# A change to a kernel

A Trainium2 kernel in raw Bass. Each change is traced through the code before it is run; then its result is given, and at the end why.

## The inputs

From the reference program:

~~~python
D_MODEL = 1024
BATCH = 1
SEQ = 512
DEPTH = 2
CTX_LEN = 256
GRID_W = 64
HEAD_DIM = 64
ROPE_BASE = 10000.0
EPS = 1e-6
NEG_INF = -1e30
GDN_HEADS = D_MODEL // 128
GDN_DIM = 64
GDN_CHUNK = 64
SHORT_CONV = 3
DIFF_HEADS = D_MODEL // 256
DIFF_DIM = 64
DIFF_VDIM = 2 * DIFF_DIM
Q_BLOCK = 128
SWA_HEADS = D_MODEL // 128
SWA_KV_HEADS = 2
SWA_GROUP = SWA_HEADS // SWA_KV_HEADS
SWA_WINDOW = 128
SWA_BLOCK = 128
HY_CH = D_MODEL // 2
HY_ORDER = 2
HY_BANDS = 16
HY_EMB = 1 + 2 * HY_BANDS
HY_HID = 64
HY_MIN_DECAY = math.log(1e-2) / 1.5
HY_MAX_DECAY = math.log(1e-2) / 0.3
D_FF = ((8 * D_MODEL // 3 + 127) // 128) * 128
FFN_CONV = 3
N_MOD = 6
AB_SPLITS = (3 * GDN_HEADS * GDN_DIM, GDN_HEADS * GDN_DIM, 2 * GDN_HEADS, 2 * GDN_HEADS,
             DIFF_HEADS * 2 * DIFF_DIM, DIFF_HEADS * 2 * DIFF_DIM, DIFF_HEADS * DIFF_VDIM)
AB_OUT = GDN_HEADS * GDN_DIM + DIFF_HEADS * DIFF_VDIM
CD_OUT = SWA_HEADS * HEAD_DIM + HY_CH
~~~

The reference program's inputs, by name, type and shape:

~~~text
x: float32 [1, 512, 1024]
c: float32 [1, 1024]
ctx: float32 [1, 256, 1024]
c_ctx: float32 [1024]
w_mod: float32 [2, 1024, 6144]
b_mod: float32 [2, 6144]
norm_g: float32 [2, 4, 1024]
ffn_w_up: float32 [2, 1024, 5632]
ffn_conv: float32 [2, 3, 5632]
ffn_w_down: float32 [2, 2816, 1024]
ab_w_in: float32 [1, 1024, 3616]
ab_w_out: float32 [1, 1024, 1024]
gdn_conv: float32 [1, 3, 1536]
gdn_a_log: float32 [1, 2, 8]
gdn_dt_bias: float32 [1, 2, 8]
gdn_norm_g: float32 [1, 64]
diff_lambda: float32 [1, 4, 64]
diff_norm_g: float32 [1, 128]
cd_w_in: float32 [1, 1024, 2304]
cd_w_out: float32 [1, 1024, 1024]
swa_sink: float32 [1, 8]
hy_conv: float32 [1, 3, 1536]
hy_w1: float32 [1, 33, 64]
hy_b1: float32 [1, 64]
hy_w2: float32 [1, 64, 64]
hy_b2: float32 [1, 64]
hy_w3: float32 [1, 64, 2048]
hy_freq: float32 [1, 2, 64]
hy_bias: float32 [1, 2, 512]
~~~

## The kernel

This version passes the check below. Parts that the changes do not touch are left out, as marked.

~~~python
import math
from contextlib import ExitStack
import numpy as np
import concourse.bass as bass
from concourse import mybir
F32 = mybir.dt.float32
ALU = mybir.AluOpType
ACT = mybir.ActivationFunctionType
AX = mybir.AxisListType
D = 1024
KT = D // 128
N_X, N_Z = 512, 256
N_ALL = N_X + N_Z
TX, TZ = N_X // 128, N_Z // 128
TT = TX + TZ
D_FF = 2816
FT = D_FF // 128
# ... lines 18 to 28 left out
RING = 4
# ... lines 30 to 42 left out
    def put(name, a, rows=128):
# ... lines 44 to 102 left out
class Core:
# ... lines 104 to 106 left out
        self.mem = ctx.enter_context(nc.sbuf_tensor("mem", [128, 53200], F32))
        self.ps = ctx.enter_context(nc.psum_tensor("banks", [128, 8, 512], F32))
# ... lines 109 to 113 left out
        self.rows = self.mem[:, self.at - TT * D:self.at]
# ... lines 115 to 119 left out
        self.gates = self.room(4 * D).rearrange("p (v u d) -> p v u d", v=2, u=2)
        self.ht = self.room(KT * N_ALL)
        self.ring = self.room(RING * SLOT)
        self.small = self.room(12 * 96 + 16)
        self.arena = self.mem[:, self.at:53200]
# ... lines 125 to 134 left out
    def plan(self, name, views):
        self.range_of[name] = (len(self.loads), len(self.loads) + len(views))
        self.loads += views
# ... lines 138 to 140 left out
    def issue(self, sp, stage, freed, ahead=RING, earlier=None):
# ... lines 142 to 150 left out
    def stream(self, sp, stage, ahead=RING):
        hi = self.range_of[stage][1]
        for n in range(self.issued, min(hi + ahead, self.range_of["cd_out"][0] if hi < self.range_of["cd_out"][1] else len(self.loads))):
            if n - RING in self.used:
                sp.wait_ge(*self.used[n - RING])
            src = self.loads[n]
            sp.dma_start(self.slot(n, src.shape[1], src.shape[2]), src).then_inc(self.slot_in[n % RING], 16)
            self.issued = n + 1
# ... lines 159 to 199 left out
class Modulation:
    LOADS = 6 * 4
    def __init__(self, c, l):
        self.c, self.l = c, l
        o = c.arena_size - 3072
        self.mod, self.bias = c.arena[:, o:o + 1536], c.arena[:, o + 1536:o + 3072]
        self.gain = c.small[:, 0:512]
        self.weights = c.arena[:, o - 2048:o].rearrange("p (k n) -> p k n", k=2)
# ... lines 208 to 239 left out
    def drain(self, i, bank):
        c = self.c
        for g in range(4):
            p = slice(32 * g, 32 * g + 2)
            last = c.nc.vector.tensor_tensor(self.mod[p, 256 * i:256 * i + 256], c.ps[p, bank, 0:256],
                                             self.bias[p, 256 * i:256 * i + 256], ALU.add)
        return last
def ht_view(c):
    return c.ht.rearrange("p (k t) -> p k t", k=KT)
def token_tile(c, t):
    return c.x[:, t, :] if t < TX else c.z[:, t - TX, :]
def plan_all(c):
    a = c.a
    ktiles = lambda w: w.rearrange("(k p) n -> p k n", p=128)
    chunks = lambda w, n=256: [ktiles(w)[:, :, i:i + n] for i in range(0, w.shape[1], n)]
    down = lambda w: [ktiles(w)[:, h * 11:(h + 1) * 11, i:i + 128] for i in range(0, D, 128) for h in range(2)]
    by_pairs = lambda w, parts: [ktiles(w)[:, 11 * h + lo:11 * h + hi, i:i + 256]
                                 for i in range(0, D, 256) for lo, hi in parts for h in range(2)]
    def up(w):
        both = chunks(w, 128)
        return [both[i] for n in range(FT) for i in (n, FT + n)]
# ... lines 261 to 267 stand in the diff
    c.plan("ab_out", chunks(a["ab_w_out"][0]))
    c.plan("up0", up(a["ffn_w_up"][0]))
    c.plan("down0x", by_pairs(a["ffn_w_down"][0], FirstDownPairs.PARTS) * 2)
    c.plan("down0", down(a["ffn_w_down"][0]))
    c.plan("swa_q", chunks(cd[:, 0:512], 128))
    c.plan("hy_in", chunks(cd[:, 768:2304], 128))
    c.plan("swa_k", chunks(cd[:, 512:640], 128))
    c.plan("swa_v", chunks(cd[:, 640:768], 128))
    c.plan("cd_out", chunks(a["cd_w_out"][0]))
    c.plan("up1", up(a["ffn_w_up"][1]))
    c.plan("down1", by_pairs(a["ffn_w_down"][1], DownPairs.PARTS) * 2)
# ... lines 279 to 288 left out
def outc(c):
    return c.arena[:, 0:KT * N_ALL].rearrange("p (k t) -> p k t", k=KT)
def diff_buffers(c):
    o = KT * N_ALL
    qk = c.arena[:, o:o + 8 * N_ALL].rearrange("p (k t) -> p k t", k=8)
    v = c.arena[:, o + 8 * N_ALL:o + 8 * N_ALL + TT * 512].rearrange("p (t e) -> p t e", t=TT)
    return qk, v, o + 8 * N_ALL + TT * 512
def diff_attention(c):
    nc = c.nc
    st, sem = stage(c)
    qk, v, o = diff_buffers(c)
    out = outc(c)
    prob = c.arena[:, o:o + 6 * N_ALL].rearrange("p (b s m) -> p b s m", b=3, s=2)
    o += 6 * N_ALL
    turned = c.arena[:, o:o + 2 * N_ALL].rearrange("p (b m) -> p b m", b=2)
# ... lines 304 to 322 left out
    with st, nc.Block() as block:
# ... lines 324 to 389 left out
        def _(act):
# ... lines 391 to 398 left out
            def turned_copy(u):
# ... lines 400 to 403 left out
                nc.scalar.activation(turned[:, u % 2, N_X:N_ALL], turn[:, N_X:N_ALL], ACT.Copy).then_inc(turned_sb, 1)
# ... lines 405 to 484 left out
def gdn_projections(c):
    nc = c.nc
    st, sem = stage(c)
# ... lines 488 to 490 left out
    n_pairs, n_conv, n_norm = 8, 6, 4
# ... lines 492 to 498 left out
    with st, nc.Block() as block:
        names = ("strassen", "copied", "whole", "weights_joined", "tokens_joined", "drained", "convolved", "finished", "squared",
                 "summed", "kept", "logged", "rooted", "normed", "gate_done", "dve_chain", "gain_in")
        (strassen, copied, whole, weights_joined, tokens_joined, drained, convolved, finished, squared, summed, kept, logged,
# ... lines 503 to 513 left out
        def _(pe):
# ... lines 515 to 521 left out
            for i in range(n_pairs):
                w1, w2 = fast.weights(i, 0), fast.weights(i, 1)
                s1, s2, s4 = fast.sums(i)
                def times(name, weights, tokens):
                    q = 7 * i + fast.ORDER.index(name) - len(fast.bank_order)
                    if q >= 0:
# ... lines 528 to 530 left out
                        else:
                            pe.wait_ge(whole, 7 * of + fast.FREED[owner])
# ... lines 533 to 553 left out
        def _(act):
            f = nc.scalar.activation
            def middle(i, part):
                n = 2 * i + part
                act.wait_ge(whole, 7 * i + 6 + part)
                if i:
                    act.wait_ge(convolved, n - 1)
                f(qkv[:, n, :], raw(i, part), ACT.Identity, scale=gdn_tap(c, 1, n)).then_inc(drained, 1)
# ... lines 562 to 569 left out
            def open_gate(i):
                for part in range(2):
                    act.wait_ge(whole, 7 * i + 6 + part)
                    f(raw(i, part), raw(i, part), ACT.Silu).then_inc(gate_done, 1)
            for i in range(n_pairs):
# ... lines 575 to 580 left out
                f(raw(i, 0)[:, 0:fast.half], fast.out(i, "p1"), ACT.Copy).then_inc(copied, 1)
# ... lines 582 to 599 left out
        def _(dve):
            v = nc.vector
            link = chain(dve, dve_chain)
            def join_tokens():
                v.tensor_tensor(fast.t1, fast.b12, fast.b11, ALU.subtract).then_inc(tokens_joined, 1)
                dve.wait_ge(tokens_joined, 1)
                v.tensor_tensor(fast.t2, fast.b22, fast.t1, ALU.subtract).then_inc(tokens_joined, 1)
# ... lines 607 to 610 left out
            def join_weights(i):
                w1, w2 = fast.weights(i, 0), fast.weights(i, 1)
                s1, s2, s4 = fast.sums(i)
                for part in range(2):
                    c.arrived(dve, lo + 2 * i + part)
                v.tensor_tensor(s1, w2[:, 0:4], w2[:, 4:8], ALU.add).then_inc(weights_joined, 1)
                dve.wait_ge(weights_joined, 4 * i + 1)
                v.tensor_tensor(s2, s1, w1[:, 0:4], ALU.subtract).then_inc(weights_joined, 1)
                v.tensor_tensor(w2[:, 0:4], w1[:, 0:4], w2[:, 0:4], ALU.subtract).then_inc(weights_joined, 1)
                dve.wait_ge(weights_joined, 4 * i + 2)
                v.tensor_tensor(s4, w1[:, 4:8], s2, ALU.subtract).then_inc(weights_joined, 1)
# ... lines 622 to 624 left out
            def add_up(i, to, one, name):
                dve.wait_ge(strassen, 7 * i + fast.ORDER.index(name) + 1)
                v.tensor_tensor(to, one, fast.out(i, name), ALU.add).then_inc(whole, 1)
# ... lines 628 to 630 left out
            for i in range(n_pairs):
# ... lines 632 to 636 left out
                if 0 < i <= n_conv:
                    for n in (2 * (i - 1), 2 * (i - 1) + 1):
                        dve.wait_ge(drained, n + 1)
                        tile = raw(i - 1, n % 2)
                        convolve(c, link, qkv[:, n, :], tile, tile[:, N_X:N_ALL], N_Z, lambda t: gdn_tap(c, t, n)).then_inc(convolved, 1)
# ... lines 642 to 649 left out
                dve.wait_ge(whole, 7 * i + 1)
                add_up(i, second[0], first[1], "p7")
                dve.wait_ge(whole, 7 * i + 3)
# ... lines 653 to 656 left out
                dve.wait_ge(whole, 7 * i + 5)
# ... lines 658 to 672 left out
    st, sem = stage(c)
# ... lines 674 to 676 left out
    bank = lambda g, what: c.ps[:, 4 * (g % 2) + what, :]
# ... lines 678 to 738 left out
        self.kd, self.Y, self.S, self.T, self.X, self.D = (take(2) for _ in range(6))
# ... lines 740 to 744 left out
    st, sem = stage(c)
# ... lines 746 to 752 left out
    rows = lambda name, s: small(c, name)[:, 8 * s:8 * s + 8].unsqueeze(2).to_broadcast([128, 8, 64])
# ... lines 754 to 1134 left out
    st, sem = stage(c)
# ... lines 1136 to 1181 left out
def mix_and_up_programs(c, l, z, name, src, sem):
# ... lines 1183 to 1187 left out
    unit_banks, turn_banks = ((0, 1, 2, 3), ((4, 5), (6, 7))) if z else ((0, 2, 4, 6), ((1, 3), (5, 7)))
    out_lo, up_lo = c.range_of[name][0], c.range_of[f"up{l}"][0]
    ht = ht_view(c)
# ... lines 1191 to 1198 left out
    early, late = ((0, N_X), (N_X, N_ALL)) if z else ((0, 256), (256, N_X))
# ... lines 1200 to 1203 left out
    norm_rooted, scaled, turned, act_norm, dve_norm = (sem(n) for n in ("norm_rooted", "scaled", "turned",
                                                                      "act_norm", "dve_norm"))
    act_chain, up_product, drained, convolved, gated, done, dve_chain = \
        (sem(n) for n in ("act_chain", "up_product", "drained", "convolved", "gated", "done", "dve_chain"))
    strassen, copied, whole, weights_joined, tokens_joined, hidden_joined = \
        (sem(n) for n in ("strassen", "copied", "whole", "weights_joined", "tokens_joined", "hidden_joined"))
# ... lines 1210 to 1213 left out
    def tensor(pe):
# ... lines 1215 to 1224 left out
        def turn(i):
            pe.wait_ge(scaled, i + 1)
            if i >= 2:
                pe.wait_ge(act_norm, i - 1)
                pe.wait_ge(dve_norm, i - 1)
# ... lines 1230 to 1246 left out
        for i in range(last_pair):
            pe.wait_ge(act_norm, i + 1)
            pe.wait_ge(dve_norm, i + 1)
# ... lines 1250 to 1255 left out
        pe.wait_ge(act_norm, len(tiles))
        pe.wait_ge(dve_norm, len(tiles))
        for n in range(begun):
            for half in range(2):
                up(n, half, late).then_inc(up_product, 1)
        for n in range(begun, FT):
# ... lines 1262 to 1264 left out
            def times(name, weights, tokens):
                q = 7 * i + fast.ORDER.index(name)
                if q >= 8:
# ... lines 1268 to 1270 left out
                    else:
                        pe.wait_ge(whole, 7 * of + fast.FREED[owner])
# ... lines 1273 to 1292 left out
    def scalar(act):
        f = nc.scalar.activation
        square_link, link = chain(act, squared), chain(act, act_chain)
        def keep(n):
# ... lines 1297 to 1300 left out
            f(y[:, t % 4, 256 * j:256 * j + 256], c.ps[:, unit_banks[n % 4], 0:256], ACT.Copy).then_inc(act_out, 1)
# ... lines 1302 to 1312 left out
        def modulate(i):
# ... lines 1314 to 1318 left out
            last.then_inc(act_norm, 1)
# ... lines 1320 to 1335 left out
        def middle(n, half):
            act.wait_ge(whole, 7 * (n - begun) + 6 + half)
# ... lines 1338 to 1342 left out
            f(dst[:, 0:n_all], fast.raw(n, half), ACT.Identity, scale=middle_tap(n, half)).then_inc(drained, 1)
        for n in range(begun):
            for half in range(2):
# ... lines 1346 to 1350 left out
                f(dst[:, 0:N_X], c.ps[:, bank, :], ACT.Identity, scale=middle_tap(n, half)).then_inc(drained, 1)
                if z:
                    f(dst[:, N_X:n_all], c.ps[:, bank + 1, 0:z], ACT.Identity,
                      scale=middle_tap(n, half)).then_inc(drained, 1)
                if half == 0 and n:
                    gate(n - 1)
        for n in range(begun, FT):
# ... lines 1358 to 1361 left out
            f(fast.raw(n, 0)[:, 0:fast.half], fast.out(i, "p1"), ACT.Copy).then_inc(copied, 1)
# ... lines 1363 to 1366 left out
    def vector(dve, between):
# ... lines 1368 to 1392 left out
        def modulate(i):
# ... lines 1394 to 1399 left out
            last.then_inc(dve_norm, 1)
# ... lines 1401 to 1418 left out
        def join_tokens():
            dve.wait_ge(act_norm, len(tiles))
            dve.wait_ge(dve_norm, len(tiles))
            v.tensor_tensor(fast.t1, fast.b12, fast.b11, ALU.subtract).then_inc(tokens_joined, 1)
            dve.wait_ge(tokens_joined, 1)
            v.tensor_tensor(fast.t2, fast.b22, fast.t1, ALU.subtract).then_inc(tokens_joined, 1)
            dve.wait_ge(tokens_joined, 2)
            v.tensor_tensor(fast.t4, fast.b21, fast.t2, ALU.subtract).then_inc(tokens_joined, 1)
# ... lines 1427 to 1429 left out
        def join_weights(n):
            i = n - begun
            s1, s2, s4 = fast.sums(n)
            a11, a12 = fast.weights(n, 0)[:, 0:4, :], fast.weights(n, 0)[:, 4:8, :]
            a21, a22 = fast.weights(n, 1)[:, 0:4, :], fast.weights(n, 1)[:, 4:8, :]
            for half in range(2):
                c.arrived(dve, up_lo + 2 * n + half)
            v.tensor_tensor(s1, a21, a22, ALU.add).then_inc(weights_joined, 1)
            dve.wait_ge(weights_joined, 4 * i + 1)
            v.tensor_tensor(s2, s1, a11, ALU.subtract).then_inc(weights_joined, 1)
            v.tensor_tensor(a21, a11, a21, ALU.subtract).then_inc(weights_joined, 1)
            dve.wait_ge(weights_joined, 4 * i + 2)
            v.tensor_tensor(s4, a12, s2, ALU.subtract).then_inc(weights_joined, 1)
        def add_up(i, to, one, name):
            dve.wait_ge(strassen, 7 * i + fast.ORDER.index(name) + 1)
            v.tensor_tensor(to, one, fast.out(i, name), ALU.add).then_inc(whole, 1)
        def convolve_pair(n, half):
            dve.wait_ge(drained, per * 2 * begun + 2 * (n - begun) + half + 1)
# ... lines 1448 to 1463 left out
        for n in range(begun):
# ... lines 1465 to 1467 left out
            for half in range(2):
                dve.wait_ge(drained, per * (2 * n + half + 1))
# ... lines 1470 to 1474 left out
        for n in range(begun, FT):
# ... lines 1476 to 1486 left out
            dve.wait_ge(whole, 7 * i + 1)
            add_up(i, value_rows[0], gate_rows[1], "p7")
            dve.wait_ge(whole, 7 * i + 3)
            add_up(i, value_rows[1], value_rows[0], "p5")
            add_up(i, gate_rows[1], gate_rows[1], "p5")
            dve.wait_ge(whole, 7 * i + 5)
# ... lines 1493 to 1500 left out
    def gathered(pe):
        pe.wait_ge(whole, 7 * (FT - begun))
# ... lines 1503 to 1508 left out
    st, sem = stage(c)
# ... lines 1510 to 1523 left out
class FastPairs:
    ORDER = ("p1", "p2", "p6", "p5", "p7", "p3", "p4")
    FREED = {"p6": 1, "p2": 2, "p7": 3, "p5": 5, "p3": 6, "p4": 7}
    def __init__(self, c, lo, n_all, sums_of_tokens, bank_order, ht=None):
        self.c, self.lo, self.bank_order = c, lo, bank_order
        self.half = h = n_all // 2
        ht = ht_view(c) if ht is None else ht
# ... lines 1531 to 1542 left out
class PairFeatures(FastPairs):
    def __init__(self, c, sem, lo, n_pairs, n_rope, ht, n_all, token_sums, places, dst, raw, work, turn_banks, taps=None):
        FastPairs.__init__(self, c, lo, n_all, (token_sums[0], token_sums[1], token_sums[3]), places, ht)
        self.t3 = token_sums[2][:, 0:4 * self.half].rearrange("p (k t) -> p k t", k=4)
        self.n_pairs, self.n_rope, self.n_all, self.dst, self.raw, self.taps = n_pairs, n_rope, n_all, dst, raw, taps
        self.turn_banks = turn_banks
        self.turned_cos, self.turned_sin = (work[:, 1024 * i:1024 * i + 1024].rearrange("p (b t) -> p b t", b=2) for i in range(2))
        names = ("features_strassen", "features_copied", "features_whole", "features_weights", "features_tokens", "features_drained",
                 "features_convolved", "features_rotated", "features_done", "features_chain")
        (self.strassen, self.copied, self.whole, self.weights_joined, self.tokens_joined, self.drained, self.convolved,
         self.rotated, self.done, self.dve_chain) = (sem(n) for n in names)
        for n in range(2 * n_pairs):
            c.used[lo + n] = (self.strassen, 7 * (n // 2) + 7)
    def times(self, pe, i, name, weights, tokens):
        q = 7 * i + self.ORDER.index(name) - len(self.bank_order)
        if q >= 0:
# ... lines 1559 to 1561 left out
            else:
                pe.wait_ge(self.whole, 7 * of + self.FREED[owner])
# ... lines 1564 to 1566 left out
    def rotate(self, pe, n):
        pe.wait_ge(self.whole, 7 * (n // 2) + 6 + n % 2)
        behind = len(set(self.turn_banks))
        if n >= behind:
            pe.wait_ge(self.done, n - behind + 1)
        self.c.nc.tensor.matmul(self.c.ps[:, self.turn_banks[n % 2], :], self.c.tab["rot"], self.dst(n)[:, 0:N_X],
                                start=True, stop=True).then_inc(self.rotated, 1)
    def tensor(self, pe, between):
        for i in range(self.n_pairs):
            w1, w2 = self.weights(i, 0), self.weights(i, 1)
            s1, s2, s4 = self.sums(i)
            for part in range(2):
                self.c.arrived(pe, self.lo + 2 * i + part)
            self.times(pe, i, "p1", w1[:, 0:4], self.b11)
            if 0 < i <= self.n_rope:
                self.rotate(pe, 2 * i - 2)
            self.times(pe, i, "p2", w1[:, 4:8], self.b21)
            if 0 < i <= self.n_rope:
                self.rotate(pe, 2 * i - 1)
            pe.wait_ge(self.tokens_joined, 2)
            pe.wait_ge(self.weights_joined, 4 * i + 2)
            self.times(pe, i, "p6", s2, self.t2)
            between(pe, i, -1)
            self.times(pe, i, "p5", s1, self.t1)
            between(pe, i, 0)
            pe.wait_ge(self.tokens_joined, 4)
            pe.wait_ge(self.weights_joined, 4 * i + 4)
            self.times(pe, i, "p7", w2[:, 0:4], self.t3)
# ... lines 1595 to 1603 stand in the diff
        if n >= 2:
            act.wait_ge(self.convolved, n - 1)
        self.c.nc.scalar.activation(self.dst(2 * i + n % 2), self.raw(2 * i + n % 2), ACT.Identity,
                                    scale=self.taps(1, n)).then_inc(self.drained, 1)
    def scalar(self, act, between):
        for i in range(self.n_pairs + 1):
            if i > self.n_rope:
                for part in range(2):
                    self.middle(act, 2 * (i - 1 - self.n_rope) + part)
            if i < self.n_pairs:
                act.wait_ge(self.strassen, 7 * i + 1)
                self.c.nc.scalar.activation(self.raw(2 * i)[:, 0:self.half], self.out(i, "p1"), ACT.Copy).then_inc(self.copied, 1)
                between(act, i)
    def join_tokens(self, dve, n):
        v = self.c.nc.vector
        if n:
            dve.wait_ge(self.tokens_joined, n if n < 3 else 2)
        to, one, other = ((self.t1, self.b12, self.b11), (self.t2, self.b22, self.t1), (self.t3, self.b22, self.b12),
                          (self.t4, self.b21, self.t2))[n]
        v.tensor_tensor(to, one, other, ALU.subtract).then_inc(self.tokens_joined, 1)
    def join_weights(self, dve, i):
        v = self.c.nc.vector
        w1, w2 = self.weights(i, 0), self.weights(i, 1)
        s1, s2, s4 = self.sums(i)
        for part in range(2):
            self.c.arrived(dve, self.lo + 2 * i + part)
        v.tensor_tensor(s1, w2[:, 0:4], w2[:, 4:8], ALU.add).then_inc(self.weights_joined, 1)
        dve.wait_ge(self.weights_joined, 4 * i + 1)
        v.tensor_tensor(s2, s1, w1[:, 0:4], ALU.subtract).then_inc(self.weights_joined, 1)
        v.tensor_tensor(w2[:, 0:4], w1[:, 0:4], w2[:, 0:4], ALU.subtract).then_inc(self.weights_joined, 1)
        dve.wait_ge(self.weights_joined, 4 * i + 2)
        v.tensor_tensor(s4, w1[:, 4:8], s2, ALU.subtract).then_inc(self.weights_joined, 1)
    def add_up(self, dve, i, late):
        h = self.half
        (x11, x12), (x21, x22) = ([self.raw(2 * i + part)[:, at:at + h] for at in (0, h)] for part in range(2))
        def add(to, one, name):
            dve.wait_ge(self.strassen, 7 * i + self.ORDER.index(name) + 1)
            self.c.nc.vector.tensor_tensor(to, one, self.out(i, name), ALU.add).then_inc(self.whole, 1)
        if not late:
# ... lines 1643 to 1646 left out
        dve.wait_ge(self.whole, 7 * i + 1)
        add(x21, x12, "p7")
        dve.wait_ge(self.whole, 7 * i + 3)
        add(x22, x21, "p5")
        add(x12, x12, "p5")
        dve.wait_ge(self.whole, 7 * i + 5)
        add(x12, x12, "p3")
        add(x21, x21, "p4")
    def turn_rows(self, dve, link, n):
        c, v = self.c, self.c.nc.vector
        dve.wait_ge(self.whole, 7 * (n // 2) + 6 + n % 2)
# ... lines 1658 to 1662 left out
    def convolve_row(self, dve, link, n):
        i = self.n_rope + n // 2
        dve.wait_ge(self.drained, n + 1)
# ... lines 1666 to 1755 left out
class RowChain:
    def __init__(self, c, sem, n_chunks, ht=None, y=None):
        self.c, self.ht = c, ht
# ... lines 1759 to 1764 left out
        (self.squared, self.summed, self.rooted, self.inverted, self.gated, self.added, self.norm_squared, self.norm_rooted,
         self.norm_inverted, self.scaled, self.turned, self.act_norm, self.dve_norm) = (sem(n) for n in names)
# ... lines 1767 to 1798 left out
    def turn(self, pe, i, banks, depth=1):
        c = self.c
        pe.wait_ge(self.scaled, i + 1)
        if i >= depth:
            pe.wait_ge(self.act_norm, i - depth + 1)
            pe.wait_ge(self.dve_norm, i - depth + 1)
# ... lines 1805 to 1808 left out
    def modulate_act(self, act, i, banks):
# ... lines 1810 to 1815 left out
        last.then_inc(self.act_norm, 1)
    def modulate_dve(self, dve, i, banks):
# ... lines 1818 to 1824 left out
        last.then_inc(self.dve_norm, 1)
class Down:
    CHUNKS, BANKS = 8, 4
    def __init__(self, c, sem, rows, side, pairs):
        self.c, self.rows, self.side, self.pairs = c, rows, side, pairs
# ... lines 1830 to 1850 left out
    def keep_act(self, act, n):
        j, t = self.units[n]
        act.wait_ge(self.product, n + 1)
        self.c.nc.scalar.activation(self.rows.y[:, t, 128 * j:128 * j + 128], self.c.ps[:, n % self.BANKS, 0:128],
                                    ACT.Copy).then_inc(self.act_out, 1)
    def keep_dve(self, dve, n):
# ... lines 1857 to 1860 left out
        if n % 8 == 7:
            self.pairs.drain(dve, 4 + n // 8)
# ... lines 1863 to 1868 left out
class DownPairs:
    PARTS = ((0, 6), (6, 11))
    ORDER = ("p1", "p2", "p6", "p5", "p7", "p3", "p4")
    FREED = {"p6": 1, "p2": 2, "p7": 3, "p5": 5, "p3": 6, "p4": 7}
    STEPS, PER_GROUP, LOADS = 8, 4, "down1"
    def __init__(self, c, sem, rows):
        self.c, self.rows, self.n_parts = c, rows, len(self.PARTS)
        self.lo = c.range_of[self.LOADS][0]
        names = ("pairs_product", "pairs_copied", "pairs_whole", "pairs_joined")
        self.product, self.copied, self.whole, self.joined = (sem(n) for n in names)
# ... lines 1879 to 1923 left out
    def step(self, pe, s, complete=None):
        c, group = self.c, s // self.PER_GROUP
        for part in range(self.n_parts):
# ... lines 1927 to 1929 left out
            def times(name, rows, weights):
                if s and part == 0:
                    if name == "p1":
                        pe.wait_ge(self.copied, s)
                    else:
                        pe.wait_ge(self.whole, 7 * (s - 1) + self.FREED[name])
# ... lines 1936 to 1960 left out
    def keep_first(self, act, s):
        act.wait_ge(*self.done(s, "p1"))
        self.c.nc.scalar.activation(self.place(s, 0, 0), self.out("p1"), ACT.Copy).then_inc(self.copied, 1)
    def gather(self, dve, s):
        y11, y12, y21, y22 = (self.place(s, b, j) for b in range(2) for j in range(2))
        def add_up(to, one, name):
            dve.wait_ge(*self.done(s, name))
            self.c.nc.vector.tensor_tensor(to, one, self.out(name), ALU.add).then_inc(self.whole, 1)
# ... lines 1969 to 1971 left out
        dve.wait_ge(self.whole, 7 * s + 1)
        add_up(y21, y12, "p7")
        dve.wait_ge(self.whole, 7 * s + 3)
        add_up(y22, y21, "p5")
        add_up(y12, y12, "p5")
        dve.wait_ge(self.whole, 7 * s + 5)
        add_up(y12, y12, "p3")
        add_up(y21, y21, "p4")
    def square(self, act, s):
        for n, (b, j, ready) in enumerate(((0, 0, 2), (1, 1, 4), (0, 1, 6), (1, 0, 7)), 4 * s):
            t, chunk = 2 * (s // self.PER_GROUP) + b, 2 * (s % self.PER_GROUP) + j
            act.wait_ge(self.whole, 7 * s + ready)
# ... lines 1984 to 1987 left out
class FirstDownPairs(DownPairs):
    PARTS = ((0, 4), (4, 8), (8, 11))
    LOADS = "down0x"
    def __init__(self, c, sem, rows, side):
# ... lines 1992 to 1996 left out
        late, gate, spare = c.ht[:, 4 * D:6 * D], c.gates[:, 0].rearrange("p u d -> p (u d)"), c.arena[:, FT * N_ALL:]
        whole = lambda ap: [ap[:, 128 * lo:128 * hi] for lo, hi in self.PARTS]
# ... lines 1999 to 2016 left out
    def join_rows(self, dve, group, part):
# ... lines 2018 to 2021 left out
        if group and part == 0:
            dve.wait_ge(*self.done(self.PER_GROUP - 1, "p4"))
# ... lines 2024 to 2049 left out
    def drain(self, dve, part):
        if part == 0:
            dve.wait_ge(self.rows_in, self.side.ROWS_IN)
        dve.wait_ge(self.mod_used, 8 * (part + 1))
        self.side.drain(part, self.side_bank(part)).then_inc(self.mod_drained, 1)
class Features:
    def __init__(self, c, name, n_tiles, dst, kind, sem, banks, z=0, taps=None, cols=256, work=None, turn_banks=(6, 7)):
        self.c, self.name, self.n_tiles, self.dst, self.kind, self.z, self.taps = c, name, n_tiles, dst, kind, z, taps
        self.turn_banks = turn_banks
# ... lines 2059 to 2061 left out
        self.product, self.drained, self.done, self.rotated, self.dve_chain = (sem(f"{name}_{n}") for n in names)
# ... lines 2063 to 2069 left out
    def rotate(self, pe, n):
        c = self.c
        pe.wait_ge(self.drained, self.per_tile * n + 1)
        behind = len(set(self.turn_banks))
        if n >= behind:
            pe.wait_ge(self.done, n - behind + 1)
        c.nc.tensor.matmul(c.ps[:, self.turn_banks[n % 2], :], c.tab["rot"], self.raw[:, n % 2, :],
                           start=True, stop=True).then_inc(self.rotated, 1)
    def tensor(self, pe, ht, between=None):
        c, slots = self.c, len(self.banks)
        for n in range(self.n_tiles):
            if n >= slots:
                pe.wait_ge(self.drained, self.per_tile * (n - slots + 1))
                if self.kind == "conv":
                    pe.wait_ge(self.done, n - slots + 1)
            if n % self.per == 0:
                c.arrived(pe, self.lo + n // self.per)
            w = c.slot(self.lo + n // self.per, KT, self.cols)[:, :, n % self.per * 128:n % self.per * 128 + 128]
            for k in range(KT):
                last = c.nc.tensor.matmul(c.ps[:, self.bank(n)[0], :], w[:, k, :], ht[:, k, 0:N_X],
                                          start=k == 0, stop=k == KT - 1)
                if self.z:
                    last = c.nc.tensor.matmul(c.ps[:, self.bank(n)[1], 0:self.z], w[:, k, :], ht[:, k, N_X:N_X + self.z],
                                              start=k == 0, stop=k == KT - 1)
            last.then_inc(self.product, 1)
            if self.kind == "rope" and n:
                self.rotate(pe, n - 1)
            if between:
                between(pe, n)
        if self.kind == "rope":
            self.rotate(pe, self.n_tiles - 1)
    def scalar(self, act, between=None):
        c = self.c
        f = c.nc.scalar.activation
        for n in range(self.n_tiles):
# ... lines 2105 to 2112 left out
            else:
                f(self.dst[:, n, 0:N_X], px, ACT.Identity, scale=self.taps(1, n)).then_inc(self.drained, 1)
            if between:
                between(act, n)
    def vector(self, dve, between=None):
# ... lines 2118 to 2120 left out
        for n in range(self.n_tiles):
            dve.wait_ge(self.drained, self.per_tile * n + 1)
# ... lines 2123 to 2133 left out
def down_and_project(c):
    nc, a = c.nc, c.a
    st, sem = stage(c)
    ht = c.arena[:, 0:KT * N_ALL].rearrange("p (k t) -> p k t", k=KT)
    _, q, k_, _, v_, _, _, u, work = cd_buffers(c)
    rows = RowChain(c, sem, Down.CHUNKS, ht)
# ... lines 2140 to 2142 left out
    n_pairs, n_rope = 8, 2
# ... lines 2144 to 2147 left out
    fast = PairFeatures(c, sem, c.range_of["swa_q"][0], n_pairs, n_rope, ht, N_X, [c.ht[:, i * D:(i + 1) * D] for i in range(4)],
                        (4, 5, 0, 2), row, raw, work[:, 1024:3072], (6, 7),
                        lambda t, n: hy_tap(c, t, n))
    swa_k = Features(c, "swa_k", 1, k_, "rope", sem, [(1, 3)], z=N_Z, cols=128, work=work)
# ... lines 2152 to 2154 left out
    side_banks, turn_banks, late_banks = (2, 3, 4, 5), (4, 5), (1, 3)
    gate_banks = (1, 3, 6, 7)
    with st, nc.Block() as block:
        v_product, v_act, v_dve = sem("v_product"), sem("v_act"), sem("v_dve")
# ... lines 2159 to 2168 left out
        def _(pe):
# ... lines 2170 to 2173 left out
            pe.wait_ge(pairs.whole, 7 * pairs.STEPS)
# ... lines 2175 to 2181 left out
            def others(pe, i, late):
                if (i, late) == (0, -1):
                    pe.wait_ge(down.act_out, n_units // 2)
                if (i, late) == (0, 1):
                    pe.wait_ge(down.dve_out, n_units // 2)
                    rows.turn(pe, TX, late_banks)
                    pe.wait_ge(pairs.mod_drained, 6)
                if (i, late) == (1, 0):
                    rows.turn(pe, TX + 1, late_banks)
                if (i, late) == (3, 0):
                    pe.wait_ge(fast.done, 2 * n_rope)
                    pe.wait_ge(rows.act_norm, TT)
                    pe.wait_ge(rows.dve_norm, TT)
                    spread.turn_columns(1, gate_banks)
                if (i, late) in ((6, 0), (7, 0)):
                    pe.wait_ge(spread.gates_dve, 2)
                    pe.wait_ge(spread.gates_act, 2)
                    net.multiply(pe, i - 6)
                if (i, late) == (4, 1):
                    pe.wait_ge(spread.columns, 9)
                    spread.turn_gate(pe, 0, 0, 0, gate_banks)
                if (i, late) == (5, 1):
                    spread.turn_gate(pe, 1, 1, 0, gate_banks)
            pe.wait_ge(rows.act_norm, TX)
            pe.wait_ge(rows.dve_norm, TX)
# ... lines 2207 to 2210 left out
            pe.wait_ge(fast.copied, n_pairs)
            pe.wait_ge(fast.whole, 7 * n_pairs)
            w = c.slot(v_lo, KT, 128)
            for t in range(TT):
                bank = (0, 2, 4, 5)[t % 4]
                if t >= 4:
                    pe.wait_ge(v_dve if t % 2 else v_act, (t - 4) // 2 + 1)
# ... lines 2218 to 2222 left out
        def _(act):
# ... lines 2224 to 2247 left out
            def others(act, i):
                if i == 0:
                    rows.norm_root(act, TX + 1)
                    rows.modulate_act(act, TX, late_banks)
                if i == 1:
                    rows.modulate_act(act, TX + 1, late_banks)
                if i == 7:
                    net.sine(act, 0)
                if i in (4, 5):
                    act.wait_ge(rows.added, TT)
                    spread.keep_gate_act(act, i - 4, i - 4, 0, gate_banks)
# ... lines 2259 to 2261 left out
            for t in range(0, TT, 2):
                act.wait_ge(v_product, t + 1)
                nc.scalar.activation(v_[:, t, :], c.ps[:, (0, 2, 4, 5)[t % 4], 0:128], ACT.Copy).then_inc(v_act, 1)
        @block.vector
        def _(dve):
            dve.wait_ge(c.tables_back, 32)
            parts = pairs.n_parts
            for s in range(pairs.STEPS):
# ... lines 2270 to 2282 left out
                if s % 2:
                    pairs.drain(dve, s // 2)
            for q in range(n_units):
# ... lines 2286 to 2297 left out
                if q == 10:
                    dve.wait_ge(rows.act_norm, TX)
                    dve.wait_ge(rows.dve_norm, TX)
# ... lines 2301 to 2312 left out
            def others(dve, i):
                if i == 0:
                    rows.modulate_dve(dve, TX, late_banks)
                if i == 1:
                    rows.modulate_dve(dve, TX + 1, late_banks)
                if i == 2:
                    dve.wait_ge(pairs.mod_drained, 6)
                    spread.weight_gates(dve)
                if i == 3:
                    spread.keep_columns(dve, 1, gate_banks)
                if i in (4, 5):
                    dve.wait_ge(rows.added, TT)
                    spread.keep_gate_dve(dve, i - 4, i - 4, 0, gate_banks)
                if i in (6, 7):
                    net.reduce(dve, i - 6)
            fast.vector(dve, others)
            swa_k.vector(dve)
            for t in range(1, TT, 2):
                dve.wait_ge(v_product, t + 1)
                nc.vector.tensor_copy(v_[:, t, :], c.ps[:, (0, 2, 4, 5)[t % 4], 0:128]).then_inc(v_dve, 1)
def up_down_and_store(c):
    nc = c.nc
    st, sem = stage(c)
    rows = RowChain(c, sem, Down.CHUNKS)
# ... lines 2337 to 2383 left out
class GdnGates:
# ... lines 2385 to 2417 left out
        for bank, tokens in zip(banks, (slice(0, N_X), slice(N_X, N_ALL))):
# ... lines 2419 to 2424 left out
    def keep(self, act, banks):
# ... lines 2426 to 2428 left out
        f(self.groups[:, N_X:N_ALL], c.ps[:, banks[1], 0:N_Z], ACT.Copy).then_inc(self.kept, 1)
# ... lines 2430 to 2454 left out
        self.dve(eng, v.tensor_scalar(self.small("work"), alpha, -1.0, None, ALU.mult))
        self.dve(eng, v.tensor_tensor(self.small("work"), self.small("work"), alpha, ALU.min))
# ... lines 2457 to 2503 left out
        self.rows = c.small[:, 768:1024].rearrange("p (u d) -> p u d", u=4)
# ... lines 2505 to 2527 left out
def first_block(c):
    nc, a = c.nc, c.a
    st, sem = stage(c)
    ht = ht_view(c)
    out = outc(c).rearrange("p k t -> p (k t)")
    qk, v_, _ = diff_buffers(c)
    batch_rows = qk.rearrange("p k t -> p (k t)")[:, 0:512].rearrange("p (j c) -> p j c", j=4)
# ... lines 2535 to 2543 left out
    y = c.arena[:, KT * N_ALL + D:KT * N_ALL + D + TT * D].rearrange("p (t d) -> p t d", t=TT)
    rows = RowChain(c, sem, 1, ht, y)
# ... lines 2546 to 2549 left out
    gates = GdnGates(c, sem, out[:, 5632:6144], c.arena[:, 16384:16384 + N_ALL])
    lam = Lambda(c, sem)
    mod_lo, v_lo = c.range_of["mod0"][0], c.range_of["diff_v"][0]
    n_first = 8
    v_units = [(j, t) for j in range(2) for t in range(TT)]
    with st, nc.Block() as block:
# ... lines 2556 to 2558 left out
        mod_product, mod_drained, bias_in, gain_in = (sem(n) for n in ("mod_product", "mod_drained", "bias_in", "gain_in"))
        side_in = [sem("side_in_0"), sem("side_in_1")]
        v_product, v_act, v_dve = sem("v_product"), sem("v_act"), sem("v_dve")
        n_rows = sum(len(b) for b in batches[1:])
        first_rows_in = sem("first_rows_in")
        for n in range(n_first):
# ... lines 2565 to 2571 stand in the diff
        @block.sync
        def _(sp):
            def load_rows(j, came):
                r = 0
                for v in batches[j]:
                    sp.dma_start(batch_rows[r:r + v.shape[0], j, :], v).then_inc(came, 16)
                    r += v.shape[0]
            load_rows(0, first_rows_in)
            sp.dma_start(c.table[:, 0:128], a["t_table"][:, 0:128]).then_inc(ident_in, 16)
# ... lines 2581 to 2587 stand in the diff
        @block.gpsimd
        def _(pool):
            m.load_biases(pool, bias_in)
            gates.load(pool)
            m.load_gains(pool, gain_in)
# ... lines 2593 to 2601 left out
        def _(pe):
# ... lines 2603 to 2623 left out
                rows.turn(pe, t, (2 * (t % 4), 2 * (t % 4) + 1), 4)
            pe.wait_ge(rows.act_norm, TT)
            pe.wait_ge(rows.dve_norm, TT)
            def side(pe, q):
                if q % 4 == 0 and q >= n_first + 8:
# ... lines 2629 to 2635 stand in the diff
                if n == 1:
                    gates.pick(pe, 7)
                if n == 5:
# ... lines 2639 to 2649 stand in the diff
                    c.arrived(pe, v_lo + j)
                w = c.slot(v_lo + j, KT, 256)
                for k in range(KT):
                    last = nc.tensor.matmul(c.ps[:, bank, 0:256], ht[:, k, t * 128:(t + 1) * 128], w[:, k, :],
# ... lines 2654 to 2659 stand in the diff
                    pe.wait_ge(diff_qk.done, 8)
                    spread.turn_columns(1, (4, 5, 6, 7))
                if n == 7:
                    pe.wait_ge(spread.columns, 9)
                if n >= 8:
                    spread.turn_gate(pe, n - 8, (n - 8) // 2, n % 2, (4, 5, 6, 7))
        @block.scalar
        def _(act):
# ... lines 2668 to 2670 left out
            act.wait_ge(columns, 1)
            nc.scalar.activation(c.sc.rearrange("p k u -> p u k"),
                                 c.cols[:, 0, 64:80].rearrange("p (u k) -> p u k", u=2), ACT.Silu).then_inc(cond, 1)
            for t in range(TT):
                rows.norm_root(act, t, (x_in[t], 16))
# ... lines 2676 to 2694 stand in the diff
        def _(dve):
            v = nc.vector
            def keep_batch(j):
                n = sizes[j]
                dve.wait_ge(rows_turned, j + 1)
# ... lines 2700 to 2708 left out
            for i in range(2):
                dve.wait_ge(mod_product, 4 * i + 4)
                m.drain(i, 6 + i).then_inc(mod_drained, 1)
            spread.keep_columns(dve, 0, (4, 5, 6, 7))
            dve.wait_ge(spread.columns, 5)
            for t in range(TX, TT):
                rows.scale(dve, t)
            for t in range(TT):
                rows.modulate_dve(dve, t, (2 * (t % 4), 2 * (t % 4) + 1))
# ... lines 2718 to 2741 stand in the diff
                    drain(dve, 5)
                    dve.wait_ge(mod_drained, 6)
                    dve.wait_ge(gain_in, m.GAINS_IN)
                    spread.weight_gates(dve)
                if n == 6:
# ... lines 2747 to 2749 left out
def layer_ab(c):
# ... lines 2751 to 2756 left out
    mix_and_up(c, 0, N_Z, "ab_out", outc(c))
    down_and_project(c)
def cd_buffers(c):
    at = [KT * N_ALL]
    def take(n):
        at[0] += n
        return c.arena[:, at[0] - n:at[0]]
    out = c.arena[:, 0:KT * N_X].rearrange("p (k t) -> p k t", k=KT)
# ... lines 2765 to 2768 left out
    work = c.arena[:, at[0]:at[0] + 3072]
# ... lines 2770 to 2772 left out
    return out, q, k, k2, v, prob, turned, u, work
class Hyena:
    def __init__(self, c):
# ... lines 2776 to 2778 left out
        self.out = c.arena[:, 0:KT * N_X].rearrange("p (k t) -> p k t", k=KT)
        self.w3 = c.arena[0:HEAD, 4 * N_X:8 * N_X]
        self.fwd = four(c.arena[:, 4096:6144])
        self.kern = [four(c.ring[:, 4096 * i:4096 * i + 4096]) for i in range(2)]
        self.lags = four(c.ht[:, 0:4096])
# ... lines 2784 to 2787 left out
        spare = c.gates[:, :, 1, :].rearrange("p v (h n) -> p v h n", h=2)
# ... lines 2789 to 2794 left out
        self.v, self.x1, self.z1b = (tiles(c.ht[:, 2048 * i:2048 * i + 2048]) for i in range(3))
        u = 6144 + 3584
        self.spec = four(c.arena[:, u + 6144:u + 6144 + 4096])
# ... lines 2798 to 2807 left out
        self.c, self.hy, self.bank = c, hy, bank
# ... lines 2809 to 2845 left out
class Filters:
# ... lines 2847 to 2916 left out
    def keep_even(self, act, n):
        c, hy = self.c, self.hy
        if not self.is_lag(n):
            f, s = (n % 8 - 4) // 2, n % 2
            act.wait_ge(self.product, 2 * n + 1)
            c.nc.scalar.activation(hy.kern[n // 8][:, s, f], c.ps[:, self.banks[0], :], ACT.Copy).then_inc(self.even_kept, 1)
# ... lines 2923 to 2971 left out
def attention_and_filters(c):
    nc, a = c.nc, c.a
    st, sem = stage(c)
    out, q_, k_, k2, v_, prob, turned, _, _ = cd_buffers(c)
# ... lines 2976 to 2979 left out
    n_pairs = len(pairs)
# ... lines 2981 to 2988 left out
    with st, nc.Block() as block:
# ... lines 2990 to 3057 left out
        def _(act):
# ... lines 3059 to 3070 left out
            def turned_copy(u):
# ... lines 3072 to 3075 left out
                nc.scalar.activation(turned[:, u % 4, 0:n], turn[:, 0:n], ACT.Copy).then_inc(turned_sb, 1)
# ... lines 3077 to 3143 left out
def convolutions(c):
    nc, a = c.nc, c.a
    v = nc.vector
    st, sem = stage(c)
# ... lines 3148 to 3151 left out
    bank = lambda order, f: 4 * ((order + f) % 2)
# ... lines 3153 to 3155 left out
    with st, nc.Block() as block:
# ... lines 3157 to 3167 left out
        def _(pe):
# ... lines 3169 to 3172 left out
            def forward(order, f):
                for odd in range(2):
                    if f == 0:
                        if order:
                            pe.wait_ge(gated, 2 * odd + 2)
                        else:
                            pe.wait_ge(v_act, 2)
                            pe.wait_ge(v_dve, 2)
# ... lines 3181 to 3322 left out
~~~

## The check

Each version is built for the chip and then run in the instruction-level simulator with its race detector on. The run must end, and the outputs must be finite and agree with the reference within bounds. A version can fail by a data race, a semaphore race, a deadlock, NaN or inf, wrong values, a read of memory that it has not written, or a refusal by the build. The simulator fills memory that was never written with NaN and refuses most reads of bytes that still belong to an earlier tile.

## Change 1, to the kernel above

~~~diff
--- before.py
+++ after.py
@@ -261,7 +261,7 @@
     mods = lambda w: [ktiles(w)[:, k:k + 2, i * D:(i + 1) * D] for i in range(6) for k in range(0, KT, 2)]
     ab, cd = a["ab_w_in"][0], a["cd_w_in"][0]
     c.plan("mod0", mods(a["w_mod"][0])[0:8])
-    c.plan("diff_qk", chunks(ab[:, 2080:3104]))
+    c.plan("diff_qk", chunks(ab[:, 2080:3104], 128))
     c.plan("diff_v", chunks(ab[:, 3104:3616]))
     c.plan("gdn_qkv", chunks(ab[:, 0:1536], 128))
     c.plan("gdn_gate", chunks(ab[:, 1536:2048], 128))
@@ -1595,9 +1595,6 @@
             self.times(pe, i, "p3", s4, self.b22)
             self.times(pe, i, "p4", w2[:, 4:8], self.t4)
             between(pe, i, 1)
-        if self.n_rope == self.n_pairs:
-            for n in (2 * self.n_pairs - 2, 2 * self.n_pairs - 1):
-                self.rotate(pe, n)
     def middle(self, act, n):
         i = self.n_rope + n // 2
         act.wait_ge(self.whole, 7 * i + 6 + n % 2)
@@ -2565,7 +2562,11 @@
             c.used[mod_lo + n] = (mod_product, n + 1)
         for j in range(2):
             c.used[v_lo + j] = (v_product, TT * (j + 1))
-        diff_qk = Features(c, "diff_qk", 8, qk, "rope", sem, [(0, 1), (2, 3)], z=N_Z, work=out[:, 0:3072], turn_banks=(6, 6))
+        token_sums = [y[:, 0:6, :].rearrange("p t d -> p (t d)")[:, 1536 * i:1536 * i + 1536] for i in range(4)]
+        qk_row = lambda n: qk[:, n, :]
+        diff_qk = PairFeatures(c, sem, c.range_of["diff_qk"][0], 4, 4, ht, N_ALL, token_sums, (0, 1, 2, 3), qk_row, qk_row,
+                               out[:, 0:2048], (6, 6))
+        v_banks = (1, 0, 2, 3)
         side_at = [1, 1, 2, 2, 2, 2, 2, 2]
         side_done = [n_first + sum(side_at[:n + 1]) for n in range(8)]
         side_bank = lambda q: 4 + q // 4 % 2
@@ -2581,7 +2582,7 @@
             c.prefetch(sp, "mod0")
             for j in range(1, len(batches)):
                 load_rows(j, rows_in)
-            c.stream(sp, "mod0", ahead=1)
+            c.stream(sp, "mod0", ahead=2)
             sp.dma_start(c.table[:, 128:TABLE_COLS], a["t_table"][:, 128:TABLE_COLS]).then_inc(table_in, 16)
             c.stream(sp, "diff_qk")
             c.stream(sp, "diff_v")
@@ -2629,7 +2630,10 @@
                     pe.wait_ge(mod_drained, q // 4 - 1)
                 pe.wait_ge(side_in[q % 2], 16 * ((q - n_first) // 2 + 1))
                 m.product(q, side_weights[q % 2], side_bank(q)).then_inc(mod_product, 1)
-            def others(pe, n):
+            def others(pe, i, late):
+                if late < 0:
+                    return
+                n = 2 * i + late
                 if n == 0:
                     pe.wait_ge(table_in, 16)
                     gates.multiply(pe, ht, (7, 5))
@@ -2639,11 +2643,11 @@
                     gates.sum(pe, 7)
                 for q in range(side_done[n] - side_at[n], side_done[n]):
                     side(pe, q)
-            diff_qk.tensor(pe, ht, others)
+            diff_qk.tensor(pe, others)
             for n, (j, t) in enumerate(v_units):
-                bank = n % 4
+                bank = v_banks[n % 4]
                 if n < 4:
-                    pe.wait_ge(diff_qk.drained, 16)
+                    pe.wait_ge(diff_qk.whole, 7 * 3 + FastPairs.FREED[("p7", "p5", "p3", "p4")[n]])
                 else:
                     pe.wait_ge(v_dve if n % 2 else v_act, (n - 4) // 2 + 1)
                 if t == 0:
@@ -2654,6 +2658,7 @@
                                             start=k == 0, stop=k == KT - 1)
                 last.then_inc(v_product, 1)
                 if n in (0, 2):
+                    diff_qk.rotate(pe, 6 + n // 2)
                     side(pe, m.LOADS - 2 + n // 2)
                 if n == 5:
                     pe.wait_ge(mod_drained, 6)
@@ -2676,19 +2681,19 @@
             act.wait_ge(spread.columns, 5)
             for t in range(TT):
                 rows.modulate_act(act, t, (2 * (t % 4), 2 * (t % 4) + 1))
-            def others(act, n):
-                if n == 0:
+            def others(act, i):
+                if i == 0:
                     gates.keep(act, (7, 5))
-                if n == 2:
+                if i == 1:
                     gates.soften(act)
                     lam.exp(act)
-                if n == 7:
+                if i == 3:
                     gates.exps(act)
             diff_qk.scalar(act, others)
             for n, (j, t) in enumerate(v_units):
                 if n % 2 == 0:
                     act.wait_ge(v_product, n + 1)
-                    nc.scalar.activation(v_[:, t, 256 * j:256 * j + 256], c.ps[:, n % 4, 0:256], ACT.Copy).then_inc(v_act, 1)
+                    nc.scalar.activation(v_[:, t, 256 * j:256 * j + 256], c.ps[:, v_banks[n % 4], 0:256], ACT.Copy).then_inc(v_act, 1)
                 if n >= 8:
                     spread.keep_gate_act(act, n - 8, (n - 8) // 2, n % 2, (4, 5, 6, 7))
         @block.vector
@@ -2718,24 +2723,30 @@
             def drain(dve, i):
                 dve.wait_ge(mod_product, 4 * i + 4)
                 m.drain(i, side_bank(4 * i)).then_inc(mod_drained, 1)
-            def others(dve, n):
-                if n == 1:
+            def others(dve, i):
+                if i == 0:
                     gates.spread(dve, 7)
                     lam.dot(dve)
-                if n == 3:
+                if i == 1:
                     gates.decay(dve)
                     lam.join(dve)
-                if n == 6:
+                if i == 2:
                     gates.tails(dve, 7)
-                for i in range(2, 5):
-                    if side_done[n] >= 4 * i + 4 > (side_done[n - 1] if n else 0):
-                        drain(dve, i)
+                if i:
+                    drain(dve, i + 1)
             dve.wait_ge(table_in, 16)
+            dve.wait_ge(rows.act_norm, TT)
+            dve.wait_ge(rows.dve_norm, TT)
+            for n in range(2):
+                diff_qk.join_tokens(dve, n)
+            diff_qk.join_weights(dve, 0)
+            for n in range(2, 4):
+                diff_qk.join_tokens(dve, n)
             diff_qk.vector(dve, others)
             for n, (j, t) in enumerate(v_units):
                 if n % 2:
                     dve.wait_ge(v_product, n + 1)
-                    v.tensor_copy(v_[:, t, 256 * j:256 * j + 256], c.ps[:, n % 4, 0:256]).then_inc(v_dve, 1)
+                    v.tensor_copy(v_[:, t, 256 * j:256 * j + 256], c.ps[:, v_banks[n % 4], 0:256]).then_inc(v_dve, 1)
                 if n == 1:
                     gates.weighted(dve)
                 if n == 3:
~~~

### Trace

**Step 1, hunks in order.**
- Plan: `diff_qk` goes from 4 loads of 256 columns to 8 loads of 128; later load indices move by 4.
- `PairFeatures.tensor`: the trailing `rotate` calls for `n_rope == n_pairs` go.
- `first_block` setup: `Features` becomes `PairFeatures` with 4 pairs, 4 rope pairs, `n_all` 768, token sums inside `y`, banks (0, 1, 2, 3), rows and raw both `qk[:, n, :]`, work `out[:, 0:2048]`, turn bank 6; `v_banks` is new.
- Sync: mod0 stream `ahead` 1 to 2.
- PE: callback takes `(pe, i, late)`; v units take permuted banks and wait on `diff_qk.whole`; rotations 6 and 7 move into the v loop at n = 0 and 2.
- ACT: callback by pair; v copies by `v_banks`.
- DVE: callback by pair; `drain` of 2 to 4; token and weight joins ahead of `vector`; v copies by `v_banks`.

**Step 2, plan and stream.** A load of 128 columns is 8 x 128 = 1024 floats, the shape other PairFeatures loads have. `range_of` follows the plan list, so later names shift along. PairFeatures sets `c.used[lo + n] = (self.strassen, 7 * (n // 2) + 7)` for n = 0..7: loads 0 and 1 are released at 7, loads 6 and 7 at 28. PE issues 4 x 7 = 28 products, so those values are reachable. `ahead=2` reaches loads 8 and 9, the first pair, which need mod0 loads 4 and 5 released; `c.used[mod_lo + n]` covers them. This hunk closes.

**Step 3, removed rotations.** In `tensor`, pair i = 1..3 rotates rows 2i-2 and 2i-1, that is rows 0..5. The v loop calls `diff_qk.rotate(pe, 6 + n // 2)` at n = 0 and n = 2: rows 6 and 7. Eight in all. `behind` is 1 for (6, 6), so rotation n needs `done` at n. Rotation 7 comes after two more v units, and those need only adds of pair 3. The v units 0..3 use banks 1, 0, 2, 3. Whether `drain` order in the left-out `vector` permits every wait is not visible in full, but no printed wait is left without an increment.

**Step 4, v banks.** The order p1, p2, p6, p5, p7, p3, p4 over four banks puts global product q in bank q % 4, if `out` follows `bank_order`. For pair 3, q = 21..27: p5 is 24 (bank 0), p7 25 (bank 1), p3 26 (bank 2), p4 27 (bank 3). The waits `("p7", "p5", "p3", "p4")[n]` with banks 1, 0, 2, 3 agree with that. A product has 384 fp32 columns, inside one bank of 512. Closes.

**Step 5, where the token sums live.** `y` is `c.arena[:, KT * N_ALL + D:KT * N_ALL + D + TT * D]`: 6144 + 1024 = 7168 up to 13312. Four pieces of 1536 give `t1` 7168..8704, `t2` 8704..10240, `t3` 10240..11776, `t4` 11776..13312 (`FastPairs` is passed pieces 0, 1 and 3; `t3` takes piece 2, each 4 x 384 = 1536, exactly filled).

`diff_buffers` sets `o = KT * N_ALL` and `qk = c.arena[:, o:o + 8 * N_ALL]`: 6144..12288. Row n starts at 6144 + 768n. So row 1 is 6912..7680, row 2 is 7680..8448, row 3 is 8448..9216. Rows 1 to 7 lie over `t1`..`t4`. Question: are the sums dead before the rows are written? No pair recomputes them: the DVE hunk calls `join_tokens` four times, before `diff_qk.vector`. `tensor` reads them in every pair: `self.times(pe, i, "p6", s2, self.t2)`, `"p5", s1, self.t1`, `"p7"` with `self.t3`, `"p4"` with `self.t4`, for i = 0..3. They must live until pair 3.

**Step 6, pair 0.** ACT copies p1 into row 0 (6144..6528), outside `y`. DVE writes `add(x21, x12, "p7")` into 6912..7296 once strassen is 5; p5 of pair 0 is product 4, and the Trainium skill's TensorE page says matmuls complete in program order, so that read of `t1` is over. Then `add(x22, x21, "p5")` fills 7296..7680. From here `t1` columns 7168..7680 hold feature rows, not token differences. For pair 1's p5, q = 7 + 3 - 4 = 6, so the bank owner is p4 of pair 0 and the wait is `whole` at 7. These overwrites are thus ordered ahead of the read, and the read gets wrong data: finite values, not in themselves a race.

**Step 7, pair 1.** ACT in `scalar`, i = 1: `act.wait_ge(self.strassen, 8)`, then the Copy into `self.raw(2)[:, 0:384]`, that is 7680..8064, inside `t1` (7168..8704). PE after p1 of pair 1 issues p2, p6, p5. p5 reads all of `t1`. Does PE wait for that copy before p5? The waits in between are `rotate` (`whole`, `done`), `tokens_joined` 2, `weights_joined` 6 and the bank waits: p2 is q = 4 (p7 of pair 0, `whole` 3), p6 is q = 5 (p3, `whole` 6), p5 is q = 6 (`whole` 7). The wait on `copied` 2 belongs to p7, where q = 7 names p1 of pair 1. That comes after p5. In the other direction, ACT waits only for strassen 8, whereas p5 of pair 1 brings it to 11. Nothing in the printed lines orders the ACT write of 7680..8064 with the PE read of `t1`.

**Step 8, a second pair of accesses.** Rope of row 1 finishes in place: `qk_row` is both raw and dst. Rotation 1 is issued after p2 of pair 1, and the row's result can be written after `rotated` 2, while PE moves on to p6 and p5. Row 1's first 512 columns, 6912..7424, overlap `t1` from 7168. The exact write stands in left-out lines of `turn_rows`, so it is not leaned on; Step 7 needs no left-out wait other than those inside `times`, whose visible branches are the bank ones.

**Step 9, the other token-sum users.** `join_tokens` starts after `act_norm` and `dve_norm` reach TT, so `y`'s old readers are finished; the waits on `tokens_joined` in `join_tokens` (1, then 2, 2) order `t1`, `t2` and their readers. `batch_rows` is 6144..6656, below `y`. `v_` from 12288 overlaps `t4`, but its copies follow `v_product`, after p4 of pair 3 on the same PE queue. These close.

**Step 10, side banks.** `gates.multiply` uses banks 7 and 5 at n = 0; side product 12 takes bank 5 at n = 3, after p7 of pair 1 waited `copied` 2, which ACT raises after `gates.keep` in its FIFO. Nothing found.

**Step 11, weighing.** Pair 0 already spoils `t1`, which would give wrong values at the final comparison. Before any comparison, pair 1 has ACT (and DVE, with `x12` at 8064..8448) writing into `t1` while PE reads it for p5, with no semaphore between. The race detector is expected to meet that first. A data race is the forecast.

Verdict before the run: it fails with a data race (chance of passing: 5 in 100).

### Result

The version failed with a data race.

~~~text
RaceCondition: Single-core race (core 0)
READ(mem) without proper synchronization with prior op WRITE(mem) which is Activation instruction #47, but this READ is only synchronized with Activation instructions through #46.
Prior Instruction I-952 : ACT Activation wait:S[features_strassen_1]>=8 out=[dt.float32@mem_set+38017:[[53200, 128], [1, 384]]] in=[dt.float32@banks_set+1536:[[4096, 128], [1, 384]], 0, 1, 0] func=ActivationFunctionType.Copy  update:S[features_copied_1]++1
Current Instruction I-477 :  PE Matmult out=[dt.float32@banks_set+1024:[[4096, 128], [1, 384]]] in=[dt.float32@mem_set+37889:[[53200, 128], [1, 384]], dt.float32@mem_set+26225:[[53200, 128], [1, 128]]] start_tensor_calc=False stop_tensor_calc=False tile_size=(128, 128) tile_position=(0, 0) 
~~~

## Trying a fix

Step 7 found it: Activation instruction #47 waits for features_strassen_1 >= 8 and copies p1 of pair 1 into row 2 at mem 38017..38401 (arena 7680..8064). Matmult I-477 reads 37889..38273, the second 384 columns of t1. The `token_sums` line must name space outside the feature rows, which also cures Step 6's overwrites: v_'s own copies wait for v_product, and c.gates likely is idle until its gate copies.

~~~diff
--- before.py
+++ after.py
@@ -2563,5 +2563,6 @@
         for j in range(2):
             c.used[v_lo + j] = (v_product, TT * (j + 1))
-        token_sums = [y[:, 0:6, :].rearrange("p t d -> p (t d)")[:, 1536 * i:1536 * i + 1536] for i in range(4)]
+        token_sums = [ap[:, 1536 * i:1536 * i + 1536] for ap in (v_.rearrange("p t e -> p (t e)"),
+                                                                 c.gates.rearrange("p v u d -> p (v u d)")) for i in range(2)]
         qk_row = lambda n: qk[:, n, :]
         diff_qk = PairFeatures(c, sem, c.range_of["diff_qk"][0], 4, 4, ht, N_ALL, token_sums, (0, 1, 2, 3), qk_row, qk_row,
~~~

t1 and t2 fill v_ exactly, 12288..15360 of the arena, and t3 and t4 take 3072 of the 4096 columns of c.gates. No feature row touches either. The first v_ copy waits for v_product, which follows p4 of pair 3 on PE. The risk is a left-out buffer, such as the second entry of side_weights, standing in either place, or a wait in the left-out vector method. A pass is more likely than not. Chance of passing: 74 in 100.

The patched version passed the check.

The pass confirms that the four sums now lie clear of the feature rows and that their new places hold nothing live in the simulated run; it was not run on a chip. The patch cures the fault, overwrites of Step 6 included, and gives up no part of the change. That `c.gates` is idle was a guess at left-out lines, which the pass bears out. The other hunks were not tested alone.

## Why change 1 failed

An operand formed once must keep its columns until its last read: `join_tokens` forms each sum once, and `tensor` reads all four up to pair 3. The rule comes from the code; the Trainium skill's overview adds that engines run in parallel and synchronize only through semaphores.

Before the change, `Features` kept no token sums and its work lay in `out[:, 0:3072]`, so `y` was already dead when the `qk` rows were filled over it.

A chip would be harmed too (not run): engines are independent, and pair 0's results replace part of `t1` before pair 1 reads it in any order.

The trace in hindsight. Steps 5 and 7 decided it. Recounted and holding: rows at 6144 + 768n, strassen 8 and 11, and `whole` 3, 6 and 7 for p2, p6 and p5 of pair 1.

Step 3 on waits, the "if" in Step 4 and the left-out write in Step 8 rested on unseen lines, as did the DVE write to `x12` before p5 in Step 11. The failing run leaves Steps 3, 8 and 11 open, while its message has p1 and p5 of pair 1 in banks 3 and 2, as q % 4 gives in Step 4. The patched version's pass bears out Step 3 as to deadlock and agrees with the banks of Step 4; it leaves Steps 8 and 11 open, since the sums no longer lie there. The second fault, Step 6's ordered overwrite of `t1`, follows from the code, and the patched version lacks it.

To carry over. When a once-computed operand is placed in scratch reused from another view, reduce both views to offsets in the same base and compare its last read, over all loop trips, with the first write of whatever overlaps it.
